# A change to a kernel

A Trainium2 kernel in Tile. Each change is traced through the code before it is run; then its result is given, and at the end why.

## The inputs

From the reference program:

~~~python
D_MODEL = 2048
BATCH = 1
SEQ = 256
DEPTH = 1
GRID_W = 64
CTX_LEN = 256
HEAD_DIM = 128
MIX_WIDTH = D_MODEL
ATT_HEADS = MIX_WIDTH // 2 // HEAD_DIM
KV_HEADS = ATT_HEADS // 4
GROUP = ATT_HEADS // KV_HEADS
M_HEADS = (MIX_WIDTH - ATT_HEADS * HEAD_DIM) // HEAD_DIM
ATT_Q_W = ATT_HEADS * HEAD_DIM
KV_W = KV_HEADS * HEAD_DIM
M_W = M_HEADS * HEAD_DIM
N_GATES = 4 * M_HEADS
PROJ_WIDTH = ATT_Q_W + 2 * KV_W + 4 * M_W + N_GATES
SPLIT_POINTS = (ATT_Q_W, ATT_Q_W + KV_W, ATT_Q_W + 2 * KV_W, ATT_Q_W + 2 * KV_W + 2 * M_W,
                ATT_Q_W + 2 * KV_W + 3 * M_W, ATT_Q_W + 2 * KV_W + 4 * M_W)
AXIS_DIM = HEAD_DIM // 2
ROPE_THETA = 10000.0
Q_BLOCK = 128
MLSTM_CHUNK = 64
CONV_K = 5
D_FF = 256 * ((8 * D_MODEL // 3 + 255) // 256)
N_MOD = 9
RMS_EPS = 1e-6
kernel_name = 'hybrid_gqa_mlstm_macaron_dit_layer'
_drawn_inputs = setup_inputs
def setup_inputs(seed: int = 0) -> dict:
    key = jax.random.key(seed)
    ks = jax.random.split(key, 20)
    D = D_MODEL
    nrm = lambda k, shape, scale: jax.random.normal(k, shape, jnp.float32) * scale
    f_bias = jnp.linspace(3.0, 6.0, M_HEADS, dtype=jnp.float32)
    gate_sel = jnp.array([0.0, 1.0, 0.0, 1.0], jnp.float32)
    gate_b = (nrm(ks[16], (DEPTH, 4, M_HEADS), 0.1)
              + gate_sel[None, :, None] * f_bias[None, None, :]).reshape(DEPTH, N_GATES)
    return {
        'x': nrm(ks[0], (BATCH, SEQ, D), 1.0),
        'c': nrm(ks[1], (BATCH, D), 1.0),
        'ctx': nrm(ks[2], (BATCH, CTX_LEN, D), 1.0),
        'c_ctx': nrm(ks[3], (D,), 1.0),
        'w_mod': nrm(ks[4], (DEPTH, D, N_MOD * D), 0.5 * D ** -0.5),
        'b_mod': nrm(ks[5], (DEPTH, N_MOD * D), 0.02),
        'g_norm': 1.0 + nrm(ks[6], (DEPTH, 3, D), 0.02),
        'w_ffn1_up': nrm(ks[7], (DEPTH, D, 2 * D_FF), D ** -0.5),
        'w_ffn1_down': nrm(ks[8], (DEPTH, D_FF, D), D_FF ** -0.5),
        'w_ffn2_up': nrm(ks[9], (DEPTH, D, 2 * D_FF), D ** -0.5),
        'w_ffn2_down': nrm(ks[10], (DEPTH, D_FF, D), D_FF ** -0.5),
        'w_in': nrm(ks[11], (DEPTH, D, PROJ_WIDTH), D ** -0.5),
        'q_gain': 1.0 + nrm(ks[12], (DEPTH, HEAD_DIM), 0.02),
        'k_gain': 1.0 + nrm(ks[13], (DEPTH, HEAD_DIM), 0.02),
        'conv_w': nrm(ks[14], (DEPTH, CONV_K, 2 * M_W), CONV_K ** -0.5),
        'conv_b': nrm(ks[15], (DEPTH, 2 * M_W), 0.02),
        'gate_b': gate_b,
        'm_gain': 1.0 + nrm(ks[17], (DEPTH, M_W), 0.02),
        'w_out': nrm(ks[18], (DEPTH, MIX_WIDTH, D), MIX_WIDTH ** -0.5),
        'g_final': 1.0 + nrm(ks[19], (D,), 0.02),
    }
def setup_inputs(seed=0):
    import zlib
    import numpy as np
    out = dict(_drawn_inputs(seed))
    spreads = {}
    factors = {'b_mod': 3.204,
     'g_norm': 8.0,
     'q_gain': 8.0,
     'k_gain': 8.0,
     'conv_b': 64.0,
     'm_gain': 64.0,
     'g_final': 8.395,
     'conv_w': 4.446}
    for name, (base, spread) in spreads.items():
        noise = np.random.default_rng([zlib.crc32(name.encode()), seed]).standard_normal(out[name].shape)
        drawn = base * np.exp(spread * noise) if base else spread * noise
        out[name] = __import__('jax').numpy.asarray(drawn.astype(out[name].dtype))
    for name, factor in factors.items():
        out[name] = (out[name] * factor).astype(out[name].dtype)
    return out
~~~

## The kernel

This version passes the check below. Parts that the changes do not touch are left out, as marked.

~~~python
from contextlib import ExitStack
import numpy as np
import concourse.bass as bass
import concourse.tile as tile
from concourse import mybir
from concourse._compat import with_exitstack
F32 = mybir.dt.float32
F32R = mybir.dt.float32r
BF16 = mybir.dt.bfloat16
FP8 = mybir.dt.float8e5
AF = mybir.ActivationFunctionType
ALU = mybir.AluOpType
AX = mybir.AxisListType
PSUM = bass.MemoryType.PSUM
DRAM = bass.MemoryType.DRAM
P = 128
D = 2048
KT = D // P
T = 256
HD = 128
NH = 8
NKV = 2
GRID_W = 64
D_FF = 256 * ((8 * D // 3 + 255) // 256)
NF = D_FF // P
NPRE = 3
# ... lines 27 to 32 stand in the diff
EPS = 1e-6
ISQ = HD ** -0.5
CTX, LAT = 0, 1
PAIRS = (((0, 0), (0, 1), (1, 1)), ((0, 0), (1, 0), (1, 1)))
AQ0, AK0, AV0, MQ0, MK0, MV0, MO0, GT0 = 0, 1024, 1280, 1536, 2560, 3584, 4608, 5632
@with_exitstack
def tile_layer(ctx: ExitStack, tc: tile.TileContext, I: dict, out: bass.AP):
    nc = tc.nc
    pool = lambda **k: tc.tile_pool(**k)
    cst = ctx.enter_context(pool(name="cst", bufs=1))
    wp = ctx.enter_context(pool(name="wp", bufs=2))
# ... lines 44 to 46 left out
    dr = ctx.enter_context(pool(name="dr", bufs=1, space=DRAM))
    edge = ctx.enter_context(pool(name="edge", bufs=1, side="right"))
    edge.tile([P, 56], F32, name="edge")
    def bank():
        return ps["mm"].tile([P, 512], F32, tag="mm", name="mm")
    def tbank():
        return ps["tr"].tile([P, 512], F32, tag="tr", name="tr")
    class Pinned:
        def __init__(self, engine):
            self.engine = engine
        def __getattr__(self, name):
            def issue(*a, **k):
                ins = getattr(self.engine, name)(*a, **k)
                tc.keep_in_program_order(ins)
# ... lines 61 to 68 left out
    def triangle(out, src, d):
        nc.gpsimd.affine_select(out=out, in_=src, pattern=[[d, P]], compare_op=ALU.is_ge, fill=0.0, base=0, channel_multiplier=-d)
    triangle(ident, ones, 1)
    triangle(ident, ident, -1)
    vecs = cst.tile([P, 9 * KT + 3 * KT + 16 * 5 + 16], F32, name="vecs")
    bmT = vecs[:, 0:144].rearrange("p (c k) -> p c k", c=9)
    gnT = vecs[:, 144:192].rearrange("p (c k) -> p c k", c=3)
    cwT = vecs[:, 192:272].rearrange("p (m j) -> p m j", j=5)
    cbT = vecs[:, 272:288]
    def raw_tile(n=2048):
        t = wp.tile([P, 2048], F32, tag="raw", name="raw", bufs=3)
        return t if n == 2048 else t[:, :n]
    def split(raw, n=2048):
        half = n // 2
        parts = []
        for h in range(2):
            hi = wp.tile([P, 1024], F32R, tag="hi", name="hi", bufs=4)[:, :half]
            lo = wp.tile([P, 1024], F32R, tag="lo", name="lo", bufs=4)[:, :half]
            src = raw[:, h * half : (h + 1) * half]
            nc.scalar.activation(hi, src, AF.Copy)
            vector[0].tensor_tensor(lo, src, hi.bitcast(F32), op=ALU.subtract)
            parts.append((hi, lo))
        def at(w):
            h, o = divmod(w.start, half)
            return tuple(x[:, o : o + w.stop - w.start] for x in parts[h])
        return at
    beside = {"load": iter(()), "part": iter(())}
    def load_split(src, n=2048):
        raw = raw_tile(n)
        nc.sync.dma_start(raw, src)
        wt = split(raw, n)
        next(beside["load"], None)
        return wt
    def mm3(out_ap, sh, sl, mh, ml, first, last, skip=False):
        tensor[0].matmul(out_ap, sh, mh, start=first, stop=False, skip_group_check=skip)
        tensor[0].matmul(out_ap, sh, ml, start=False, stop=False, skip_group_check=skip)
        tensor[0].matmul(out_ap, sl, mh, start=False, stop=last, skip_group_check=skip)
# ... lines 106 to 113 left out
    def normalised(x, ss4, act=False):
        s1 = sm.tile([P, 1], F32, tag="s1", name="s1")
        nc.vector.tensor_reduce(s1, ss4, axis=AX.X, op=ALU.add)
        r = rsqrt_mean(s1, D)
        if act:
            nc.scalar.activation(x, x, AF.Copy, scale=r)
        else:
            nc.vector.tensor_scalar(x, x, r, None, op0=ALU.mult)
    def sumsq4(x):
        ss4 = sm.tile([P, 4], F32, tag="ss4", name="ss4", bufs=4)
        for cb in range(NCB):
            sumsq(ss4[:, cb : cb + 1], x[:, cb * CB : (cb + 1) * CB])
        return ss4
    class Conditions:
        def __init__(self, half, load, at):
            self.half, self.load, self.at = half, load, at
    sm.tile([P, 16], F32, name="smpad", bufs=1)
    cc = sm.tile([32, P], F32, tag="gr", name="cc")
    tc.keep_in_program_order(nc.sync.dma_start(cc, I["cc"]))
    nc.scalar.activation(cc, cc, AF.Silu)
# ... lines 134 to 136 left out
    mod_rows = {i: dr.tile([2, D], F32, name=f"mod{i}") for i in (2, 5, 8)}
    mT = cst.tile([P, 9, 2, KT, 2], F32, name="mT")
    ccd = dr.tile([2, D], F32, name="ccd")
    def conditions(cB, h0, h1, seqs=(CTX, LAT)):
        for s in seqs:
            nc.sync.dma_start(cB[s], ccd[s, h0 * 1024 : h1 * 1024].partition_broadcast(P))
    def mod_half(raw, cB, junk, i, seqs, kt, h):
        for s in seqs:
            ins = nc.vector.scalar_tensor_tensor(junk() if junk else raw, raw, 1.0, cB[s], op0=ALU.mult, op1=ALU.mult, accum_out=mT[:, i, s, kt, h : h + 1], **({"saturate": False} if junk else {}))
            tc.keep_in_program_order(ins)
# ... lines 147 to 151 left out
    def mod_items(items, load, raws, n_raws, cB, junk, pace, half=None):
        waits = 0
        done = 0
        late, ahead = [], []
        def step():
            if late and late[0][0] <= done:
                mod_rows_out(*late.pop(0)[1:])
        def fetch(i, kt, h):
            raw = raws()
            load(raw, I["w_mt"][i - 2, kt, :, h * 1024 : (h + 1) * 1024])
            ahead.append(raw)
        for item in items[:n_raws]:
            fetch(*item)
        for n, (i, kt, h) in enumerate(items):
            if cB.half(h) != half:
                half = cB.half(h)
                cB.load(half)
                waits += WAIT
            while done < np.interp(n, *zip((0, 0), *pace)) + waits:
                done += 1
                step()
                yield
            seqs = (CTX, LAT) if i < 5 else (LAT,)
            mod_half(ahead.pop(0), cB.at(h), junk, i, seqs, kt, h)
# ... lines 176 to 180 left out
        while late:
            done += 1
            step()
# ... lines 184 to 186 left out
    def mod_late(sp, i0, i1, pace):
        cB = sp.tile([P, 1024], F32, name="cBl", bufs=1)
        cond = Conditions(lambda h: h, lambda h: conditions({LAT: cB}, h, h + 1, (LAT,)), lambda h: {LAT: cB})
        raws = lambda: sp.tile([P, 1024], F32, tag="sraw", name="sraw", bufs=2)
        return mod_items(half_items(i0, i1), nc.sync.dma_start, raws, 2, cond, None, pace)
    class Beside:
        def __init__(self, sp, i0, i1, early, n_early, pace):
# ... lines 194 to 201 left out
            for x in early:
                self.fetch(x, True, nc.gpsimd)
        def fetch(self, x, early, queue):
            if self.asked >= (self.n_early if early else len(self.items)):
                return
            i, kt, h = self.items[self.asked]
            pin(queue.dma_start(x, I["w_mt"][i - 2, kt, :, h * 1024 : (h + 1) * 1024]))
            self.slots[self.asked] = x, early
            self.asked += 1
        def one(self):
            i, kt, h = self.items[self.n]
            x, early = self.slots[self.n]
            mod_half(x, {LAT: self.cB}, None, i, (LAT,), kt, h)
            self.due.append((self.done + 1, self.n))
            self.n += 1
        def finish(self, n):
            i, kt, h = self.items[n]
            x, early = self.slots.pop(n)
            self.fetch(x, early, nc.sync)
            left[i] -= 1
            if not left[i]:
                self.late += [(self.done + 2, i, s, v) for s, v in mod_end(i, (LAT,))]
        def close_early(self):
            while self.n < self.n_early:
                self.one()
            while self.due:
                self.finish(*self.due.pop(0)[1:])
        def steps(self):
            half = None
            while self.n < len(self.items) or self.due or self.late:
                while self.n < len(self.items):
                    h = self.items[self.n][2]
                    if h != half:
                        half = h
                        conditions({LAT: self.cB}, h, h + 1, (LAT,))
                        self.waits += WAIT
                    if self.done < np.interp(self.n, *zip((0, 0), *self.pace)) + self.waits:
                        break
                    self.one()
                yield
                self.done += 1
                for x in [x for x in self.due if x[0] <= self.done]:
                    self.due.remove(x)
                    self.finish(*x[1:])
                if self.late and self.late[0][0] <= self.done:
                    mod_rows_out(*self.late.pop(0)[1:])
    def pin(ins):
        tc.keep_in_program_order(ins)
    def mod_end(i, seqs):
        n, q = divmod(i, 3)
        cols = []
        for s in seqs:
            dst = (SH, SC)[q][:, n, s, :] if q < 2 else sm.tile([P, KT], F32, tag="gv", name="gv")
            mod_sum(dst, i, s, slice(0, KT))
            if q == 1:
                scale_of(n, s, slice(0, KT))
            elif q == 2:
                cols.append((s, dst))
        return cols
    def mod_rows_out(i, s, v):
        pg = tbank()
        tc.keep_in_program_order(nc.tensor.transpose(pg[:KT, :P], v, ident))
# ... lines 264 to 266 left out
    def gate_bc(gp, i, s, cb, bufs=2):
        g = gp.tile([P, CB], F32, tag="gate", name="gate", bufs=bufs)
        nc.sync.dma_start(g, mod_rows[i][s, cb * CB : (cb + 1) * CB].partition_broadcast(P))
        return g
    scratch = []
    def to_hT(xs, n, s, hhi, hlo, c0, ks=range(KT)):
        for k0 in ks[::2]:
            tb = tbank()
            for kk in range(2):
                for t in range(2):
                    k = k0 + kk
                    tensor[0].transpose(tb[:, kk * 256 + t * P : kk * 256 + (t + 1) * P], xs[t][:, k * P : (k + 1) * P], ident)
            affine_split(tb.rearrange("p (k c) -> p k c", k=2), n, ((k0, s), (k0 + 1, s)), hhi[:, k0 : k0 + 2, c0 : c0 + 256], hlo[:, k0 : k0 + 2, c0 : c0 + 256])
            yield
    def affine_split(src, n, pairs, hh, hl):
        h = scratch[-1].tile([P, 2, 256], F32, tag="h", name="h", bufs=2)
        for kk, (k, s) in enumerate(pairs):
            sc, sh = SC[:, n, s, k : k + 1], SH[:, n, s, k : k + 1]
            nc.scalar.activation(hh[:, kk, :], src[:, kk, :], AF.Identity, scale=sc, bias=sh)
            if kk:
                vector[0].tensor_scalar(h[:, kk, :], src[:, kk, :], sc, sh, op0=ALU.mult, op1=ALU.add)
            else:
                nc.scalar.activation(h[:, kk, :], src[:, kk, :], AF.Identity, scale=sc, bias=sh)
        vector[0].tensor_tensor(hl, h, hh.bitcast(F32), op=ALU.subtract)
    def steps(it, n=1):
        for _ in range(n):
            next(it, None)
    def drain(it):
        for _ in it:
            pass
    def weave(main, side, every=1, skip=0):
        for n, _ in enumerate(main):
            if n >= skip and (n - skip) % every == every - 1:
                next(side, None)
    def products(wup, pre, k0, k1, hhi, hlo, early=False):
        n = (k1 - k0) * P
        most = min(2 * NPRE, 2048 // n // 2 * 2)
        def load(u0):
            nu = min(most, 2 * NPRE - u0)
            raw = raw_tile(n * nu)
            tc.keep_in_program_order(
                nc.sync.dma_start(
                    raw.rearrange("p (u c) -> p u c", u=nu),
                    wup[u0 // 2 : (u0 + nu) // 2, :, :, k0 * P : k1 * P].rearrange("f a p c -> p (f a) c"),
                )
            )
            return raw, nu
        ahead = load(0)
        if early:
            wt = split(ahead[0], n * ahead[1])
        yield
        for u0 in range(0, 2 * NPRE, most):
            raw, nu = ahead
            if u0 or not early:
                wt = split(raw, n * nu)
            if u0 + most < 2 * NPRE:
                ahead = load(u0 + most)
            for u in range(nu):
                b = pre[(u0 + u) // 2][u % 2]
                for k in range(k0, k1):
                    w = slice(u * n + (k - k0) * P, u * n + (k - k0 + 1) * P)
                    mm3(b, *wt(w), hhi[:, k, :], hlo[:, k, :], k == 0, k == KT - 1)
                yield
    xsrc = {CTX: I["ctx"], LAT: I["x"]}
    x1d = dr.tile([T, D], F32, name="x1d")
    x2d = dr.tile([T, D], F32, name="x2d")
    hcm = pool(name="hp", bufs=1, side="right")
    hpool = hcm.__enter__()
# ... lines 335 to 342 stand in the diff
        nc.tensor.transpose(pc[:, :32], cc, ident[:32, :32])
        nc.vector.tensor_copy(cP[:, :, 0:2], pc[:, :32].rearrange("p (s k) -> p k s", s=2))
        xs0 = {}
        vector[0], tensor[0] = Pinned(nc.vector), Pinned(nc.tensor)
        cB = st.tile([P, 2, D], F32, name="cB")
        junk = st.tile([P, 1024], BF16, name="junkv")
        def diagonal(s):
            m = raw_tile()[:32]
            m3 = m.rearrange("p (k c) -> p k c", k=KT)
            vector[0].tensor_tensor(
                m3, cc.unsqueeze(1).to_broadcast([32, KT, P]), ident[:32, s * KT : (s + 1) * KT].unsqueeze(2).to_broadcast([32, KT, P]), op=ALU.mult
            )
            return m
        def spread(s, m):
            for q in range(4):
                b = pre[q // 2][q % 2]
                w = slice(q * CB, (q + 1) * CB)
                tensor[0].matmul(b, ones[:32, :], m[:, w], start=True, stop=True)
                if s:
                    nc.scalar.activation(cB[:, s, w], b, AF.Copy)
                else:
                    vector[0].tensor_copy(cB[:, s, w], b)
        def x_tile(s, t, shared=False):
            x = xs0[s, t]
            ss4 = sm.tile([P, 4], F32, tag="ss4", name="ss4", bufs=4)
            for cb in range(NCB):
                if not (shared and cb % 2):
                    sumsq(ss4[:, cb : cb + 1], x[:, cb * CB : (cb + 1) * CB])
                else:
                    xc = x[:, cb * CB : (cb + 1) * CB]
                    vector[0].scalar_tensor_tensor(junk[:, :CB], xc, 1.0, xc, op0=ALU.mult, op1=ALU.mult, accum_out=ss4[:, cb : cb + 1])
            s1 = sm.tile([P, 1], F32, tag="s1", name="s1")
            vector[0].tensor_reduce(s1, ss4, axis=AX.X, op=ALU.add)
            r = rsqrt_mean(s1, D)
            for c in (slice(0, 256), slice(256, D)):
                vector[0].tensor_scalar(x[:, c], x[:, c], r, None, op0=ALU.mult)
        first_tb = pre[-1][-1]
# ... lines 380 to 404 stand in the diff
        def mod_sums(i, k0, k1, last=iter(())):
            n = (k1 - k0) * P
            nk = 2048 // n
            b = tbank()[:, :n]
            for g in range(KT // nk):
                if g == KT // nk - 1:
                    steps(last)
                raw = mod_unit()
                for j in range(nk):
                    k = nk * g + j
                    q = 32 * (j % 4)
                    tensor[0].matmul(
                        b[q : q + 32, :], cP[:, k, :], raw[:, j * n : (j + 1) * n], start=k < 4, stop=k >= KT - 4, tile_position=(0, q), skip_group_check=True
                    )
                yield
            row = st.tile([P, 256], F32, tag="row", name="row", bufs=3)[:, :n]
            nc.scalar.activation(row, b, AF.Copy)
            turns.append((i, k0, k1, row))
        def biased(i, k0, k1):
            dst = (SH, SC)[i][:, 0, :, k0:k1]
            vector[0].tensor_tensor(dst, dst, bmT[:, i, k0:k1].unsqueeze(1).to_broadcast([P, 2, k1 - k0]), op=ALU.add)
        def mod_turned():
            for i, k0, k1, row in turns:
                p2 = tbank()[:, : (k1 - k0) * P]
                for j in range(k1 - k0):
                    tensor[0].transpose(p2[:, j * P : (j + 1) * P], row[:, j * P : (j + 1) * P], ident)
                vector[0].tensor_reduce(
                    (SH, SC)[i][:, 0, :, k0:k1], p2.rearrange("p (k j x) -> p x k j", j=4, x=32)[:, 0:2], axis=AX.X, op=ALU.add
                )
# ... lines 434 to 449 stand in the diff
                            junk.bitcast(FP8), raw, 1.0, cB[:, s, :], op0=ALU.mult, op1=ALU.mult, accum_out=SH[:, 0, s, k0 : k0 + 1], saturate=False
                        )
                    biased(0, k0, k0 + 1)
            mod_turned()
# ... lines 454 to 459 stand in the diff
                    for s in (CTX, LAT):
                        for t in range(2):
                            x_turned(k0, s, t, tb)
                x_scaled(k0, tb)
            else:
                for s in (CTX, LAT):
                    drain(to_hT([xs0[s, 0], xs0[s, 1]], 0, s, hhi, hlo, 256 * s, range(k0, k1)))
            drain(prods)
            prods = following
            if k1 == KT:
                nc.sync.dma_start(ccd.rearrange("s (k p) -> (s k) p", p=P), cc)
        drain(prods)
        vector[0], tensor[0] = nc.vector, nc.tensor
    hidd = [dr.tile([P, 4, FB, P], F32, name=f"hid{n}") for n in range(NF // FB)]
    NB = NF // FB
# ... lines 475 to 481 left out
    def hid_load(n, raw):
        nc.sync.dma_start(raw, hidd[n].rearrange("p t j c -> p (t j c)"))
    def pinned(ins):
        tc.keep_in_program_order(ins)
    def split_to(dst, src):
        if len(src.shape) == 3:
            dst = dst.rearrange("p a (s c) -> p a s c", s=2)
        pinned(nc.scalar.activation(dst[:, 0], src, AF.Copy))
        pinned(nc.vector.tensor_tensor(dst[:, 1], src, dst[:, 0].bitcast(F32), op=ALU.subtract))
    def quarters(raw):
        v = raw.rearrange("p (s t c) -> p s t c", s=2, t=2)
        return [v[:, :, t, :] for t in range(2)]
    def hid_slot(tag):
        return [x.rearrange("p s k c -> p (s k c)") for x in form(tag, "hid")]
    chcm = pool(name="ch", bufs=1)
    chp = chcm.__enter__()
    chain_ = [chp.tile([P, 2048], F32, name=f"chain{c}") for c in range(2)]
    accum = lambda dst, src: nc.gpsimd.dma_start(dst, src, accum_op=ALU.add)
    with pool(name="f1u", bufs=1) as f1u:
        junk8 = sm.tile([P, 512], BF16, tag="junk", name="junk8", bufs=1).bitcast(FP8)
        cBh = f1u.tile([P, 2, 1024], F32, name="cBh")
        def sraw():
# ... lines 504 to 531 stand in the diff
        quarter = lambda t, kh: [x[:, :, t, 8 * kh : 8 * kh + 8, :] for x in hv]
        a11, a12, a21, a22 = quarter(0, 0), quarter(0, 1), quarter(1, 0), quarter(1, 1)
        s3 = a21
        def token_forms():
            sub = lambda o, x, y: nc.vector.tensor_tensor(o, x, y, op=ALU.subtract)
            neg_sub = lambda o, x, y: nc.vector.scalar_tensor_tensor(o, x, -1.0, y, op0=ALU.mult, op1=ALU.subtract)
            def parts(s, x):
                return x[0][:, s].bitcast(F32), x[1][:, s].bitcast(F32)
            def put(dst, s, v):
                nc.scalar.activation(dst[0][:, s], v, AF.Copy)
                sub(dst[1][:, s], v, dst[0][:, s].bitcast(F32))
# ... lines 543 to 572 left out
        steps(forms, 2)
        turn = []
        def turned():
            if not turn:
                return
            n, t, ca = turn.pop(0)
            tb = tbank()
            for j in range(FB):
                nc.tensor.transpose(tb[:, j * P : (j + 1) * P], ca[:, j * P : (j + 1) * P], ident)
            stg = chp.tile([P, CB], F32, tag="stg", name="stg")
            nc.scalar.activation(stg, tb, AF.Copy, scale=-1.0)
# ... lines 584 to 591 stand in the diff
            def p1(s):
                ca[s] = ca_tile()
                nc.scalar.activation(ca[s], X[s], AF.Copy)
            def c11(s):
                add(ca[s], Z[s], ca[s])
                nc.scalar.activation(ca[s], ca[s], AF.Silu)
            def kept(s):
                cy[s] = f1u.tile([P, CB], F32, tag="cy", name="cy", bufs=2)
                nc.scalar.activation(cy[s], Y[s], AF.Copy)
            def p35(s):
                cb[s] = c12_tile()
                nc.scalar.activation(cb[s], Y[s], AF.Copy)
            def c12(s):
                add(cb[s], X[s], cb[s])
                mul(ca[s], ca[s], cb[s])
                turn.append((n, 2 * s, ca[s]))
            def c22(s):
                add(cy[s], X[s], cy[s])
                ca[s] = ca_tile()
                nc.scalar.activation(ca[s], X[s], AF.Copy)
            def c21(s):
                add(ca[s], Y[s], ca[s])
                nc.scalar.activation(ca[s], ca[s], AF.Silu)
                mul(ca[s], ca[s], cy[s])
                turn.append((n, 2 * s + 1, ca[s]))
            def chained(ab, c):
                return lambda q: accum(chain_[q], part(n, ab, c + q))
            def again(q):
                if n + 1 < NB:
                    first_chain(n + 1, q)
                else:
                    nc.sync.dma_start(chain_[q], I["w_dn1"][0, 2 * q])
            def loaded(q):
                ra[q] = raw_tile()
                nc.sync.dma_start(ra[q], part(n, 1, 2 + q))
                return ra[q]
            def plain(q):
                r = raw_tile()
# ... lines 630 to 632 left out
            order = (
# ... lines 634 to 636 left out
                (s4, loaded, Y, False, lambda q: accum(ra[q], part(n, 1, q)), p35),
                (s2, held, X, False, chained(0, 2), c12),
# ... lines 639 to 641 left out
            for m, (a, src, dst, fresh, then, use) in enumerate(order):
                if fresh:
                    dst.update({s: bank() for s in range(2)})
                for q in range(2):
                    wt = split(src(q))
                    if then:
                        then(q)
                    after(2 * m + q)
                    for s in range(2):
                        for j in range(4):
                            k = 4 * q + j
                            hi, lo = a[0][:, s, k, :], a[1][:, s, k, :]
                            mm3(dst[s], hi, lo, *wt(slice(j * CB, (j + 1) * CB)), fresh and k == 0, k == 7, True)
                        if q and use:
                            use(s)
                        elif not s:
                            turned()
        halves = [cBh[:, q, :] for q in range(2)]
# ... lines 660 to 665 stand in the diff
                cond.load(0)
            if step == 7:
                drain(forms)
            if step > 7:
                steps(side)
        def last_steps(step):
            if step not in (6, 7, 8, 9):
                steps(side)
            if step == 6:
                raws.extend(hid_slot("n"))
            if step in (6, 8):
                hid_load(step // 2 - 3, raws[step // 2 - 3].bitcast(F32))
            if step == 10:
                place0.extend(x.rearrange("p (a c) -> p a c", a=2) for x in hid_slot("s"))
            if step in (11, 12):
                split_to(place0[step - 11], quarters(raws[step - 11].bitcast(F32))[0])
        raws, place0 = [], []
        quad(1, first_steps)
        for n in range(2, NB - 1):
            quad(n, lambda step: steps(side))
# ... lines 686 to 692 left out
    scratch.append(f1)
    acc = f1.tile([P, 4, D], F32, name="acc", bufs=1)
    ss1 = {}
    col = lambda t, cb: acc[:, t, cb * CB : (cb + 1) * CB]
    sums = [hpool.tile([P, 4, 2, 1024], F32R, tag=g, name=f"sums{g}") for g in ("hh", "hl")]
    place = {g: sums[q // 4][:, q % 4] for q, g in enumerate(("a11", "a12", "n1", "s4", "s2", "s3", "a22"))}
    def two(name):
        return f1.tile([P, 2, CB], F32, tag="two", name=name)
# ... lines 701 to 709 left out
    def last_split(h):
        if not hid10:
            hid10.extend(hid_slot("s"))
        w = slice(h * 1024, (h + 1) * 1024)
        pinned(nc.scalar.activation(hid10[0][:, w], raws[0][:, w], AF.Copy))
# ... lines 715 to 735 left out
    def both_gates(cb, seqs=(CTX, LAT)):
        g = two("gate")
        for s in seqs:
            nc.sync.dma_start(g[:, s, :], mod_rows[2][s, cb * CB : (cb + 1) * CB].partition_broadcast(P))
        return g
    LAST = [(CTX, cb) for cb in (1, 3, 0, 2)] + [(LAT, cb) for cb in (2, 0, 3, 1)]
    last_gates = []
    def last_gate(i):
        if i % 4 in (0, 2) and len(last_gates) < 4:
            g = two("gate")
            last_gates.extend((g[:, 0, :], g[:, 1, :]))
        if i < len(LAST):
            s, cb = LAST[i]
            nc.sync.dma_start(last_gates[i % 4], mod_rows[2][s, cb * CB : (cb + 1) * CB].partition_broadcast(P))
    NP = (NB - 1) // 2
    def pair(p):
        X, Y, Z, ra = {}, {}, {}, {}
        gates = None
        w = lambda m, cb: I["w_dn1"][2 * p + m, cb]
        def put(t, cb, b, first=False):
            if first and p == 0:
                nc.scalar.activation(col(t, cb), b, AF.Copy)
            else:
                nc.vector.tensor_tensor(col(t, cb), col(t, cb), b, op=ALU.add)
        def through_gate(t, cb):
# ... lines 761 to 764 left out
            accum(col(t, cb), xsrc[s][tt * P : (tt + 1) * P, cb * CB : (cb + 1) * CB])
# ... lines 766 to 774 left out
        def c12(c, s):
# ... lines 776 to 784 left out
        def loaded(m, cb):
            raw = raw_tile()
            nc.sync.dma_start(raw, w(m, cb))
            return raw
        def again(c):
            if p + 1 < NP:
                nc.sync.dma_start(chain_[c], I["w_dn1"][2 * p + 2, 2 * c])
        def b22(c):
            ra[c] = loaded(1, 2 * c + 1)
            return ra[c]
        held = lambda c: chain_[c]
        GATES = {0: 0, 1: 2, 4: 1, 5: 3, 11: 0, 12: 2}
        ahead, used = [], {}
        order = (
            ("a11", held, X, True, lambda c: accum(chain_[c], w(0, 2 * c + 1)), c11x),
            ("a12", lambda c: loaded(1, 2 * c), Z, True, None, c11z),
            ("n1", held, Y, True, lambda c: accum(chain_[c], w(1, 2 * c + 1)), p5),
            ("s4", b22, Y, False, lambda c: accum(ra[c], w(0, 2 * c + 1)), p35),
            ("s2", held, X, False, lambda c: accum(chain_[c], w(1, 2 * c)), c12),
# ... lines 804 to 807 left out
        for m, (g, src, dst, fresh, then, use) in enumerate(order):
            a = place0[m] if p == 0 and m < 2 else place[g]
            for c in range(2):
                wt = split(src(c))
                if then:
                    then(c)
                for x in todo.get(2 * m + c, "").split():
                    if x.startswith("raw"):
# ... lines 816 to 818 left out
                if p == NP - 1:
                    if (2 * m + c) in GATES:
                        ahead.append(both_gates(GATES[2 * m + c]))
# ... lines 822 to 824 left out
                    if m in (1, 4, 6):
                        gates = used[c] = ahead.pop(0)
                    elif m == 5:
                        gates = used[c]
                for s in range(2):
                    if fresh:
                        dst[c, s] = tbank() if c and dst is not X else bank()
                    for j in range(FB):
                        k = slice((FB * s + j) * P, (FB * s + j + 1) * P)
                        mm3(dst[c, s], a[:, 0, k], a[:, 1, k], *wt(slice(j * CB, (j + 1) * CB)), fresh and j == 0, j == FB - 1, True)
# ... lines 835 to 837 left out
    def block_products(b, wt, t):
        for j in range(FB):
            w = slice((FB * t + j) * P, (FB * t + j + 1) * P)
            mm3(b, hid10[0][:, w], hid10[1][:, w], *wt(slice(j * CB, (j + 1) * CB)), j == 0, j == FB - 1)
    hhi = hpool.tile([P, KT, 512], F32R, tag="hh", name="hhi")
    hlo = hpool.tile([P, KT, 512], F32R, tag="hl", name="hlo")
    def adaln(s):
        for t in range(2):
            x = acc[:, 2 * s + t, :]
            normalised(x, ss1[2 * s + t], s == LAT and t)
        yield
        yield from to_hT([acc[:, 2 * s, :], acc[:, 2 * s + 1, :]], 1, s, hhi, hlo, 256 * s)
    def last1():
        norm = iter(())
        kept = {}
        for s in (CTX, LAT):
            for i, (_, cb) in [(i, x) for i, x in enumerate(LAST) if x[0] == s]:
                n = i % NCB
                c = slice(cb * CB, (cb + 1) * CB)
                wt = kept.pop(cb, None) or load_split(I["w_dn1"][NB - 1, cb])
                if s == CTX and n >= NCB - 2:
                    kept[cb] = wt
                last_gate(i + 2)
                g = last_gates[i % 4]
                for t in range(2 * s, 2 * s + 2):
                    b = bank()
                    block_products(b, wt, t)
                    a = acc[:, t, c]
                    y = chp.tile([P, CB], F32, tag="stg", name="y")
                    half_gated(y, b, g)
                    nc.vector.tensor_tensor(a, a, y, op=ALU.add)
                    if s == LAT:
# ... lines 870 to 873 left out
                    steps(norm, (1, 0, 0, 0, 2, 2, 2, 2)[2 * n + t % 2])
# ... lines 875 to 879 left out
    def products_of(bs, wt, n, ks, toks):
        for j, k in enumerate(ks):
            w = slice(j * n, (j + 1) * n)
            for t in toks:
                tt = slice(t * P, (t + 1) * P)
                mm3(bs[t], hhi[:, k, tt], hlo[:, k, tt], *wt(w), k == 0, k == KT - 1)
            next(beside["part"], None)
            yield
    def project(name, n, toks, bs):
        bs.update({t: bank()[:, :n] for t in toks})
        for g in range(4):
            wt = load_split(I[name][g], 4 * n)
            yield from products_of(bs, wt, n, range(4 * g, 4 * g + 4), toks)
    b_c = {t: bank()[:, :256] for t in range(4)}
    parts = [load_split(I["w_c"][g]) for g in range(2)]
    for s in (CTX, LAT):
        for g, wt in enumerate(parts):
            weave(products_of(b_c, wt, 256, range(8 * g, 8 * g + 8), (2 * s, 2 * s + 1)), norm1, 1, 0 if g else 4)
# ... lines 898 to 900 left out
    with ExitStack() as mx:
# ... lines 902 to 908 left out
        nc.sync.dma_start(gb, I["gate_b"].partition_broadcast(P))
        gt = one([P, 4, 32], "gt")
        v1 = {s: one([P, 2, NH, 130], f"v1{s}", tag="v1l" if s else "slotA") for s in (CTX, LAT)}
        for s in (CTX, LAT):
            nc.gpsimd.memset(v1[s][:, :, :, 128:130], 1.0)
        def ev_mv(h0, c0, bs):
            for t, b in bs.items():
# ... lines 916 to 919 left out
                nc.scalar.activation(v1[s][:, tt, h0 : h0 + nh, 0:HD], b[:, c0:].rearrange("p (h d) -> p h d", d=HD), AF.Copy)
# ... lines 921 to 923 left out
        beside["part"] = mods.steps()
# ... lines 925 to 936 left out
        negMd = dr.tile([NH, 2, T], F32, name="negMd")
        def gates():
# ... lines 939 to 945 left out
            pb = tbank()
# ... lines 947 to 955 left out
            for d in range(2):
                pu = tbank()
# ... lines 958 to 960 left out
                pu = tbank()
# ... lines 962 to 995 left out
            ph = tbank()
# ... lines 997 to 1000 left out
            pm = tbank()
# ... lines 1002 to 1015 left out
        def conv(b, ch, ns):
            y = m1.tile([P, 512], F32, tag="cy", name="cy", bufs=3)[:, : ns * T]
# ... lines 1018 to 1020 left out
            for j in (0, 1, 3, 4):
                o = j - 2
                src = slice(max(o, 0), T + min(o, 0))
# ... lines 1024 to 1042 left out
        def channels(name, h, N, b):
            wt = load_split(I[name][h])
# ... lines 1045 to 1057 left out
        st = states()
# ... lines 1059 to 1144 left out
        rope = m1.tile([P, 2, 2, P], F32, tag="cy", name="rope", bufs=3)
# ... lines 1146 to 1163 left out
            sq = m1.tile([P, 512], F32, tag="cy", name="sq", bufs=3)[:, : nh * HD]
# ... lines 1165 to 1168 left out
            xn = m1.tile([P, 512], F32, tag="cy", name="xn", bufs=3)[:, : nh * HD]
# ... lines 1170 to 1223 left out
        for n, _ in enumerate(project("w_q0", 512, (2, 3), bq[0])):
# ... lines 1225 to 1277 left out
                sq = m1.tile([P, 512], F32, tag="cy", name="msq", bufs=3)
# ... lines 1279 to 1301 left out
        for n, _ in enumerate(project("w_o1", 512, (2, 3), bo[1])):
# ... lines 1303 to 1310 left out
        for n, _ in enumerate(project("w_q1", 512, (2, 3), bq[1])):
# ... lines 1312 to 1346 left out
        def out_proj(cb, gs, bs):
            bs.extend(bank() for _ in range(2))
            for n, g in enumerate(gs):
                wt = load_split(I["w_out"][cb, g])
# ... lines 1351 to 1408 left out
        for cb in range(NCB):
            bs = []
            weave(out_proj(cb, (1,), bs), xT)
            if cb == NCB - 1:
                pre = [[bank()[:, : T + 2], bank()[:, : T + 2]] for _ in range(NPRE)]
                prods = products(I["w_up2"], pre, 0, 4, h2hi, h2lo)
# ... lines 1415 to 1437 left out
        for q in range(NCB):
            if q:
                prods = products(I["w_up2"], pre, 4 * q, 4 * q + 4, h2hi, h2lo)
# ... lines 1441 to 1448 left out
    with f2x:
# ... lines 1450 to 1457 left out
        def tail(pab, f, hids):
            sh = sm.tile([P, 2], F32, tag="den", name="shift", bufs=4)
            for i in range(2):
                nc.vector.tensor_copy(sh[:, i : i + 1], pab[i][:, T : T + 1])
            sa = sab_tile()[:, :T]
            nc.vector.tensor_tensor(sa, pab[0][:, :T], rB, op=ALU.mult)
            nc.scalar.activation(sa, sa, AF.Silu, bias=sh[:, 0:1])
            b = sab_tile()[:, :T]
            nc.vector.tensor_tensor(b, pab[1][:, :T], rB, op=ALU.mult)
            nc.vector.scalar_tensor_tensor(sa, b, sh[:, 1:2], sa, op0=ALU.add, op1=ALU.mult)
            split_hid(hids, f, sa)
# ... lines 1469 to 1471 left out
        for f in range(NPRE, FB):
            pab = []
            for ab in range(2):
                wt = load_split(I["w_up2"][f, ab])
# ... lines 1476 to 1479 left out
            sa = sab_tile()[:, :T]
# ... lines 1481 to 1541 left out
        def turned():
            if not turn:
                return
            n, t, sa, sign = turn[0]
# ... lines 1546 to 1562 left out
        def wait_turn(n, t, sa, sign):
            turn.append((n, t, sa, sign))
            turn.sort(key=lambda x: x[:2])
        def ca_tile():
            return f2b.tile([P, CB], F32, tag="ca", name="ca")
        def quad(n):
# ... lines 1569 to 1583 left out
            def c12():
# ... lines 1585 to 1602 left out
            def loaded(q):
# ... lines 1604 to 1620 left out
            for m, (a, src, dst, fresh, then, use) in enumerate(order):
                for q in range(2):
                    if q == 0 and fresh:
                        B[dst] = psx.tile([P, 512], F32, tag=dst, name=dst)
                    wt = split(src(q))
# ... lines 1626 to 1633 left out
        def up(n):
            sab = []
            for ab in range(2):
                bs = [bank() for _ in range(2)]
                for u in range(4):
                    wt = load_split(part(n, ab, u))
# ... lines 1640 to 1662 left out
        def down(n):
            assert (n, 1) in done or not n
            for cb in range(NCB):
                wt = load_split(I["w_dn2"][n, cb])
# ... lines 1667 to 1690 left out
        def before_final():
            drain(beside["load"])
# ... lines 1693 to 1702 left out
        for u, _ in enumerate(units()):
# ... lines 1704 to 1715 left out
        def last2():
            parts = []
            for cb in range(NCB):
# ... lines 1719 to 1721 left out
                raw = raw_tile()
# ... lines 1723 to 1812 left out
def kernel(**inputs):
# ... lines 1814 to 1817 left out
    I = {k[3:]: nc.dram_tensor(k, v.shape, mybir.dt.from_np(v.dtype), kind="ExternalInput").ap() for k, v in arrays.items()}
# ... lines 1819 to 1823 left out
~~~

## The check

Each version is built for the chip and then run in the instruction-level simulator with its race detector on. The run must end, and the outputs must be finite and agree with the reference within bounds. A version can fail by a data race, a semaphore race, a deadlock, NaN or inf, wrong values, a read of memory that it has not written, or a refusal by the build. The simulator fills memory that was never written with NaN and refuses most reads of bytes that still belong to an earlier tile. Tile gives a tile its slot at its first write; tiles of one tag take their slots in the order in which the code first writes them, while other ready work may be reordered; a deadlock over slots is found when the kernel is built. The race detector takes semaphore waits and drains, with what follows from them, as order. Queue order serves between TensorE's matmuls and transposes, except in the row-tile case below; on another engine it does not order a compute instruction's write after an earlier compute instruction's read, whatever the distance. It also counts as data races, when nothing orders them, two engines on one PSUM bank and 32-partition quadrant, reads included; two matmuls from different row tiles of one tiling mode into one bank and quadrant; and two Pool instructions in which different Q7 cores both read or both write the same 16 partitions, the cores being counted from each operand's start partition. A wait on an engine's compute instruction covers its earlier compute instructions. Most reads of SBUF or PSUM bytes last written under another tensor's name are refused, padding included.

## Change 1, to the kernel above

~~~diff
--- before.py
+++ after.py
@@ -27,6 +27,21 @@
 WAIT = 3
 PACE2 = 70 / 73
 BLOCKS = ((0, 1), (1, 2)) + tuple((k, k + 2) for k in range(2, 16, 2))
+def _column_plan():
+    out = []
+    for k0, k1 in BLOCKS:
+        fs = (0, 1, 2) if k1 <= 4 else (1, 2, 3) if k1 <= 10 else (2, 3, 0)
+        groups = [[(f, k0, k1) for f in fs]]
+        if k1 == 4:
+            groups.append([(3, 0, 4)])
+        elif k1 == 10:
+            groups.append([(0, 4, 10)])
+        elif k1 == KT:
+            groups.append([(1, 10, 16)])
+        out.append(groups)
+    return out
+COLUMN_PLAN = _column_plan()
+PUT_BY = {(0, 4): 3, (1, 10): 0}
 FB = 4
 CB = 512
 NCB = D // CB
@@ -335,8 +350,54 @@
     hhi = hpool.tile([P, KT, 512], F32R, tag="hh", name="hhi")
     hlo = hpool.tile([P, KT, 512], F32R, tag="hl", name="hlo")
     pre = [[bank(), bank()] for _ in range(NPRE)]
+    slot = dict(enumerate(pre))
+    put_by = {f: [dr.tile([P, CB], F32, name=f"by{f}{ab}") for ab in range(2)] for f in (0, 1)}
     with pool(name="st", bufs=1) as st:
         scratch.append(st)
+        begun, ended = set(), {}
+        for groups in COLUMN_PLAN:
+            for g in groups:
+                for f, k0, k1 in g:
+                    ended[f, (f, 4) in PUT_BY and k0 < 4 or (f, 10) in PUT_BY and k0 < 10] = k1 - 1
+        def columns(groups, early=False):
+            def load(g):
+                n = sum(2 * (k1 - k0) * P for _, k0, k1 in g)
+                raw = raw_tile(n)
+                o = 0
+                for f, k0, k1 in g:
+                    w = 2 * (k1 - k0) * P
+                    pin(nc.sync.dma_start(raw[:, o : o + w].rearrange("p (a c) -> p a c", a=2), I["w_up1"][f, :, :, k0 * P : k1 * P].rearrange("a p c -> p a c")))
+                    o += w
+                return raw, n
+            ahead = load(groups[0])
+            if early:
+                wt = split(*ahead)
+            yield
+            for i, g in enumerate(groups):
+                if i or not early:
+                    wt = split(*ahead)
+                if i + 1 < len(groups):
+                    ahead = load(groups[i + 1])
+                o = 0
+                for f, k0, k1 in g:
+                    if f not in slot:
+                        slot[f] = [tbank(), tbank()]
+                    for ab in range(2):
+                        for k in range(k0, k1):
+                            new = (f, ab) not in begun
+                            begun.add((f, ab))
+                            mm3(slot[f][ab], *wt(slice(o, o + P)), hhi[:, k, :], hlo[:, k, :], new, k in (ended[f, False], ended.get((f, True))))
+                            o += P
+                            if k % 2:
+                                yield
+                    if (f, k1) in PUT_BY:
+                        for ab in range(2):
+                            t = st.tile([P, CB], F32, tag="by", name="by", bufs=1)
+                            nc.scalar.activation(t, slot[f][ab], AF.Copy)
+                            nc.sync.dma_start(put_by[f][ab], t)
+                            begun.discard((f, ab))
+                        del slot[f]
+                        slot[PUT_BY[f, k1]] = [bank(), bank()]
         cP = st.tile([P, KT, 32], F32, name="cP")
         nc.gpsimd.memset(cP, 0.0)
         pc = tbank()
@@ -380,25 +441,15 @@
         def x_turned(k, s, t, tb=first_tb):
             o = s * 256 + t * P
             tensor[0].transpose(tb[:, o : o + P], xs0[s, t][:, k * P : (k + 1) * P], ident)
-        for s in (CTX, LAT):
-            for t in range(2):
-                x = xs0[s, t] = st.tile([P, D], F32, name=f"xs{s}{t}")
-                tc.keep_in_program_order(nc.sync.dma_start(x, xsrc[s][t * P : (t + 1) * P, :]))
-        tc.keep_in_program_order(nc.sync.dma_start(vecs, I["vecs"]))
-        diagonals = [diagonal(s) for s in (CTX, LAT)]
-        spread(CTX, diagonals[0])
-        x_tile(CTX, 0)
-        x_turned(0, CTX, 0)
-        spread(LAT, diagonals[1])
-        for s, t in ((CTX, 1), (LAT, 0), (LAT, 1)):
-            x_tile(s, t, s == LAT and t == 1)
-            x_turned(0, s, t)
         def x_scaled(k, tb):
             w = lambda x: x[:, k, :].rearrange("p (s c) -> p s c", s=2)
             affine_split(tb.rearrange("p (s c) -> p s c", s=2), 0, ((k, CTX), (k, LAT)), w(hhi), w(hlo))
         prods = iter(())
         unit = iter(range(32))
+        loaded = []
         def mod_unit():
+            if loaded:
+                return loaded.pop(0)
             raw = st.tile([P, 2048], F32, tag="mraw", name="mraw", bufs=4)
             tc.keep_in_program_order(nc.sync.dma_start(raw, I["w_m0"][next(unit)]))
             return raw
@@ -434,16 +485,29 @@
                 biased(i, k0, k1)
             turns.clear()
         turns = []
-        for k0, k1 in BLOCKS:
+        loaded.extend([mod_unit() for _ in range(2)])
+        pin(nc.sync.dma_start(vecs, I["vecs"]))
+        for s in (CTX, LAT):
+            for t in range(2):
+                x = xs0[s, t] = st.tile([P, D], F32, name=f"xs{s}{t}")
+                pin(nc.sync.dma_start(x, xsrc[s][t * P : (t + 1) * P, :]))
+        diagonals = [diagonal(s) for s in (CTX, LAT)]
+        def tokens():
+            spread(CTX, diagonals[0])
+            x_tile(CTX, 0)
+            x_turned(0, CTX, 0)
+            spread(LAT, diagonals[1])
+            for s, t in ((CTX, 1), (LAT, 0), (LAT, 1)):
+                x_tile(s, t, s == LAT and t == 1)
+                x_turned(0, s, t)
+        for (k0, k1), groups in zip(BLOCKS, COLUMN_PLAN):
             kk = slice(k0, k1)
-            following = products(I["w_up1"], pre, k0, k1, hhi, hlo, k0 == 0)
+            following = columns(groups, k0 == 0)
             if k1 - k0 == 2:
                 raw = mod_unit()
             for i in range(2):
                 for _ in mod_sums(i, k0 if i else k1 - 1, k1, following if i else iter(())):
-                    steps(prods, 3 - (k1 - k0))
-                if k0 == 0:
-                    mod_turned()
+                    steps(prods, 2)
                 if not i and k1 - k0 == 2:
                     for s in (CTX, LAT):
                         vector[0].scalar_tensor_tensor(
@@ -454,6 +518,8 @@
             steps(prods)
             for s in (CTX, LAT):
                 scale_of(0, s, kk)
+            if not k0:
+                tokens()
             if k1 - k0 == 1:
                 tb = tbank() if k0 else first_tb
                 if k0:
@@ -504,28 +570,32 @@
             return f1u.tile([P, 1024], F32, tag="sraw", name="sraw", bufs=2)
         def ca_tile():
             return f1u.tile([P, CB], F32, tag="ca", name="ca", bufs=2)
-        def tail(f, pab):
-            sa = ca_tile()
-            nc.scalar.activation(sa, pab[0], AF.Silu)
-            nc.vector.tensor_tensor(sa, sa, pab[1], op=ALU.mult)
+        def tail(f, first=None):
+            sa, b = ca_tile(), slot[f][1]
+            a = slot[f][0]
+            if first:
+                nc.vector.tensor_tensor(sa, a, first[0], op=ALU.add)
+                nc.vector.tensor_tensor(first[1], b, first[1], op=ALU.add)
+                a, b = sa, first[1]
+            nc.scalar.activation(sa, a, AF.Silu)
+            nc.vector.tensor_tensor(sa, sa, b, op=ALU.mult)
             nc.sync.dma_start(hidd[0][:, :, f, :], sa.rearrange("p (t c) -> p t c", t=4))
+        def firsts(f):
+            out = [c12_tile() if f else f1u.tile([P, CB], F32, tag="cy", name="cy", bufs=2) for _ in range(2)]
+            for x, src in zip(out, put_by[f]):
+                nc.sync.dma_start(x, src)
+            return out
         def part(n, ab, c):
             return I["w_up1b"][n - 1, ab, c]
         def first_chain(n, c):
             nc.sync.dma_start(chain_[c], part(n, 0, c))
         for c in range(2):
             first_chain(1, c)
-        for f in range(NPRE):
-            tail(f, pre[f])
-        for f in range(NPRE, FB):
-            pab = []
-            for ab in range(2):
-                wt = load_split(I["w_up1"][f, ab])
-                b = bank()
-                for k in range(KT):
-                    mm3(b, *wt(slice(k * P, (k + 1) * P)), hhi[:, k, :], hlo[:, k, :], k == 0, k == KT - 1)
-                pab.append(b)
-            tail(f, pab)
+        def c12_tile():
+            return f1u.tile([P, CB], F32, tag="c12", name="c12", bufs=2)
+        first_of = {f: firsts(f) for f in (0, 1)}
+        tail(2)
+        tail(3)
         n1, s2, s4 = form("n", "n1"), form("s", "s2"), form("t", "s4")
         view = lambda x: x.rearrange("p k (s t c) -> p s t k c", s=2, t=2)
         hv = [view(x) for x in (hhi, hlo)]
@@ -584,8 +654,6 @@
             nc.sync.dma_start(hidd[n][:, t].rearrange("p j c -> p (j c)"), stg)
         add = lambda o, x, y: nc.vector.tensor_tensor(o, x, y, op=ALU.add)
         mul = lambda o, x, y: nc.vector.tensor_tensor(o, x, y, op=ALU.mult)
-        def c12_tile():
-            return f1u.tile([P, CB], F32, tag="c12", name="c12", bufs=2)
         def quad(n, after=lambda step: None):
             X, Y, Z = {}, {}, {}
             ca, cy, cb, ra = {}, {}, {}, {}
@@ -660,6 +728,8 @@
         cond = Conditions(lambda h: h, lambda h: conditions(halves, h, h + 1), lambda h: halves)
         side = mod_items(half_items(2, 5), nc.sync.dma_start, sraw, 2, cond, lambda: junk8, ((96, (NB - 2) * 14 - 2),), 0)
         def first_steps(step):
+            if step in (0, 6):
+                tail(step // 6, first_of[step // 6])
             if step in (1, 2, 3, 4, 5, 6):
                 steps(forms)
             if step == 5:
~~~

### Trace

1. Hunks in order.
 - Constants: `COLUMN_PLAN` and `PUT_BY` spread four up-projection columns over the `BLOCKS`.
 - Before `st`: `slot` (PSUM pairs by column), four DRAM tiles `by{f}{ab}`, the generator `columns`, a new tag "by" (bufs=1) in `st`, and use of "raw", "hi", "lo", "mm", "tr".
 - Middle of `st`: the x loads and `spread`/`x_tile` move into `tokens`; two `mraw` units are preloaded into `loaded`.
 - Block loop: `columns` replaces `products`; block 0's early `mod_turned` goes; `tokens()` runs in block 0.
 - `f1u`: `tail` may add a stored first part; `firsts` takes tags "cy" and "c12"; `tail(2)` and `tail(3)` run at once.
 - `c12_tile` moves up; `first_steps` runs `tail(0)` at step 0 and `tail(1)` at step 6.

2. Does the plan cover each column once? Column 0 gets k 0–4 from blocks 0 to 2, 4–10 from `(0, 4, 10)`, then 10–16. Column 1 gets 0–10, then `(1, 10, 16)`. Column 2 gets 0–16. Column 3 gets `(3, 0, 4)`, then 4–10 and 10–16. All are complete.

3. Are the start and stop flags right? `ended` becomes {(0,True):3, (0,False):15, (1,True):9, (1,False):15, (2,False):15, (3,False):15}. `begun.discard((f, ab))` makes the second half of columns 0 and 1 start afresh in new tiles. The first k of each accumulation has `new` true, and `mm3` gives `start` only to its first matmul. The flags agree with the groups.

4. Do the weight slices match the load? Block 0 has n = 3·2·128 = 768, half 384; the middle blocks have 1536, half 768; `(3, 0, 4)` has 1024, half 512; the six-k groups have 1536. Every half is a multiple of 128 and at most 1024, so no slice in `at` crosses a half. The load order is f, then a, then k, and `o += P` walks the same order.

5. Do the PSUM slots suffice in `st`? `pre` makes six "mm" tiles. After block (2,4), column 0 is copied out by `nc.scalar.activation(t, slot[f][ab], AF.Copy)`, and column 3's new banks can follow. At k1 = 10 column 1 is copied out and column 0 returns. `slot[f] = [tbank(), tbank()]` occurs only for column 1 in the last group, run by the `drain(prods)` after the loop, when the earlier `tbank` users have already been written in code order. The "by" tile with bufs=1 only makes the second copy wait for the first DMA. This part closes.

6. Are the moved reads fed? The preloaded units leave `loaded` by `pop(0)`, so units 0 and 1 still come first. Per block the unit count is 2, 2, then seven times 4, which is 32. `vecs` is loaded before `biased` reads `bmT`. `cB` is filled by `tokens()` in block 0, and its reader stands under `k1 - k0 == 2`, later. The two diagonals plus block 0's raw tile fill the three "raw" slots; block 1's load is written after `spread`, which frees one. No fault there.

7. `firsts` now. For f = 0 it takes two "cy" tiles, for f = 1 `c12_tile()` twice, each written by a DMA from `put_by`. Both tags have `bufs=2`. So from the start of `f1u` both "c12" slots belong to `first_of[1]`. Their last readers are in `tail(1, first_of[1])`: `nc.vector.tensor_tensor(sa, a, first[0], op=ALU.add)` and, for the second, `nc.vector.tensor_tensor(sa, sa, b, op=ALU.mult)` with `b = first[1]`. Neither slot is released before `sa` has been written.

8. `tail(0)` at step 0: `after(2 * m + q)` with m = 0, q = 0 comes before `use` at q = 1. Its `sa` is the third "ca" tile after those of `tail(2)` and `tail(3)`. Those are freed by their DMA out, so `tail(0)` proceeds, and its "cy" tiles are free for `kept`.

9. `tail(1)` at step 6: can its `sa` get a slot? `ca_tile` is `tag="ca", name="ca", bufs=2`. Step 6 is m = 3, q = 0. In `order`, the entry with `p35` is preceded by lines 634 to 636, three entries; together with `after(2 * m + q)` and the 14 steps per quad in the pace, that makes it m = 3, and `c12` m = 4. The entries of lines 634 to 636 are left out, but `c12` does `mul(ca[s], ca[s], cb[s])`, so `p1`, the earlier maker of `ca[s]`, must have run by then. `p1` copies X as it stands before the s2 products of m = 4 are added, and `p35` precedes those products, leaving the entries m = 0 to 2 for `p1`, `c11` and `kept`. So the "ca" first writes in code order are: tail(2), tail(3), tail(0), ca[0], ca[1], tail(1).

10. With two slots, tail(1)'s `sa` needs ca[0] or ca[1] to be released. Each is still to be read and written in `c12`, and then transposed by `turned` after `turn.append((n, 2 * s, ca[s]))`. `c12(0)` runs at m = 4 and reads `cb[0]`. `cb[0]` is first written in `p35` at m = 3, q = 1, by `cb[s] = c12_tile()` followed by `nc.scalar.activation(cb[s], Y[s], AF.Copy)`. That write needs a "c12" slot.

11. Follow the ring:
 - `sa` of tail(1) waits for a "ca" slot, held by ca[0] and ca[1].
 - ca[0] is freed only after `mul(ca[0], ca[0], cb[0])`; ca[1] likewise after cb[1].
 - cb[0] waits for a "c12" slot, held by `first_of[1]`.
 - `first_of[1][0]` is released only after the add into `sa`, and `first_of[1][1]` only after the multiply with `sa`.
 The ring closes.

12. Could reordering open it? Tiles of one tag are first written in code order, so tail(1)'s `sa` cannot precede ca[0], and cb[0] cannot precede the `first_of[1]` tiles. The in-place add into `first[1]` needs no `sa`, but the multiply that reads it afterwards does. Neither tag has a third slot: `bufs=2` is printed for both. The previous version had no such ring, because its `tail` calls all came before `quad(1)` and took no "c12" tile.

13. Remaining places. Column 1 holds both "tr" banks until tail(1), while `turned` first calls `tbank()` only after `c12` has appended, at step 9; this only adds to the wait. The operands of `tail` are legal: each vector add reads one PSUM tensor and one SBUF tensor, and `first[1]` is fp32 in SBUF. The space total while `st` is open cannot be formed from the printed lines; growth there is one 2 KiB "by" tile per partition.

14. Weighing: the slot ring between "ca" and "c12" in quad 1 holds on every schedule and is found when the kernel is built. No wrong flag, unwritten read or race was found before it. The leading alternative is a space refusal in `st`, which the printed lines do not support. The forecast is a deadlock over slots at `tail(1, first_of[1])`.

Verdict before the run: it deadlocks (chance of passing: 4 in 100).

### Result

The version deadlocked.

~~~text
DeadlockException: Deadlock detected!
Tile ca_1777 (needed by I-1778, InstTensorTensor from kernel.py::577) is waiting for a slot of tag 'ca' (without tag= or offset=, a tile's tag is its name) of pool 'f1u' (bufs=2); all of that tag's slots are held by ca_1584, ca_1598.
Tile c12_1836 (needed by I-1837, InstActivation from kernel.py::671) is waiting for a slot of tag 'c12' (without tag= or offset=, a tile's tag is its name) of pool 'f1u' (bufs=2); all of that tag's slots are held by c12_1488, c12_1489.
Tile hi_2018 (needed by I-2020, InstActivation from kernel.py::103) is waiting for a slot of tag 'hi' (without tag= or offset=, a tile's tag is its name) of pool 'wp' (bufs=4); all of that tag's slots are held by hi_1930, hi_1934, hi_1974, hi_1978.
Tile sraw_2029 (needed by I-2030, InstDMACopy from kernel.py::176) is waiting for a slot of tag 'sraw' (without tag= or offset=, a tile's tag is its name) of pool 'f1u' (bufs=2); all of that tag's slots are held by sraw_1940, sraw_1984.
Tile raw_2395 (needed by I-2396, InstDMACopy from kernel.py::694) is waiting for a slot of tag 'raw' (without tag= or offset=, a tile's tag is its name) of pool 'wp' (bufs=3); all of that tag's slots are held by raw_2192, raw_2238, raw_2356.
If the tiles on a line above must be live at the same time, raise bufs= for their tag or give some of them another tag.
  line 1890, in kernel: with tile.TileContext(nc) as tc:
~~~

## Trying a fix

Steps 9 to 11 found this ring: ca_1777, the sum in tail(1), waits for ca_1584 and ca_1598, while c12_1836 in p35 waits for c12_1488 and c12_1489. The tail must take no "ca" slot; freeing "c12" alone leaves the transposes waiting for column 1's banks.

~~~diff
--- before.py
+++ after.py
@@ -572,5 +572,5 @@
             return f1u.tile([P, CB], F32, tag="ca", name="ca", bufs=2)
         def tail(f, first=None):
-            sa, b = ca_tile(), slot[f][1]
+            sa, b = first[0] if first else ca_tile(), slot[f][1]
             a = slot[f][0]
             if first:
~~~

With the sum in first[0], tail(0) and tail(1) need only tiles already loaded and finished PSUM columns, so their slots are released without any later product or transpose. The add becomes in place, as in c11, and no space is added. "cb" and "cy" tiles now wait for the tail's DMA out, which depends on neither. The main risk is a later race or wrong value that the build failure hid. Chance of passing: 80 in 100.

The patched version passed the check.

The run confirms that the patch cures the fault: the build's ordering ends and the check passes. It was not run on a chip. No part of the change is given up, and the same line covers `tail(0)`. "The tail must take no "ca" slot" is too strong: by the printed order, a third "ca" slot would also let `tail(1)` go on. The reason given against freeing "c12" alone is also too strong: the add into `first[1]` needs no "ca" slot and is the last read of `slot[1][1]`, so by the printed lines one of column 1's two banks can go to a transpose before `tail(1)` has its sum. Freeing "c12" alone was not run.

## Why change 1 failed

A tile takes its slot at its first write, in code order within its tag, so a tile held for a later call must not wait there for a slot whose holders need its own. The rule comes from `bufs=2` and the stated slot order; the message and the run agree. Before the change the `tail` calls all stood before `quad(1)` and held no "c12" tile.

On a chip. The build stops while the instructions are being ordered, so no program exists and nothing reaches a chip.

The trace in hindsight. Steps 9 to 11 decided it, and the message bore them out tag for tag.

Step 1 is false in two places: the x loads stand before `tokens`, not in it, and `columns` is defined inside `st`, not before it. Neither bears on the forecast.

Step 9 rested on left-out entries of `order`, inferring that `p1` ran before step 6; the two held "ca" tiles bear it out. The patched version passed with the plan, the flags and `st` unchanged, so the doubt in step 13 about space is settled, and no second fault lay behind the ring.

To carry over. When a change holds tiles of one tag until a later call that also takes a tile of another tag, list both tags' first writes and last reads in code order and check that the waits between the two tags do not close into a ring.
